# A change to a kernel

A Trainium2 kernel in raw Bass for eight cores. Each change is traced through the code before it is run; then its result is given, and at the end why.

## The inputs

From the reference program:

~~~python
D_MODEL = 1024
BATCH = 16
SEQ = 2048
DEPTH = 2
N_MIXERS = 2
N_HGRN_LAYERS = (DEPTH + N_MIXERS - 1) // N_MIXERS
N_CONV_LAYERS = DEPTH // N_MIXERS
MEM_LEN = 256
HGRN_HEADS = 8
HGRN_DIM = D_MODEL // HGRN_HEADS
HGRN_CHUNK = 64
CONV_WIDTH = 31
XATTN_HEADS = 4
XATTN_DIM = D_MODEL // XATTN_HEADS
D_FF = 2816
RMS_EPS = 1e-6
LN_EPS = 1e-5
kernel_name = "hgrn2_conformer_conv_interleaved_macaron_memxattn"
def setup_inputs(seed: int = 0) -> dict:
    key = jax.random.key(seed)
    ks = iter(jax.random.split(key, 40))
    D, F, L = D_MODEL, D_FF, DEPTH
    nA, nB = N_HGRN_LAYERS, N_CONV_LAYERS
    def w(shape, fan_in):
        return jax.random.normal(next(ks), shape, jnp.float32) * (fan_in ** -0.5)
    def gain(shape):
        return 1.0 + 0.02 * jax.random.normal(next(ks), shape, jnp.float32)
    def bias(shape):
        return 0.02 * jax.random.normal(next(ks), shape, jnp.float32)
    return {
        "x": jax.random.normal(next(ks), (BATCH, SEQ, D), jnp.float32),
        "mem": jax.random.normal(next(ks), (BATCH, MEM_LEN, D), jnp.float32),
        "ffn1_norm": gain((L, D)),
        "ffn1_w_in": w((L, D, 2 * F), D),
        "ffn1_w_out": w((L, F, D), F),
        "mix_norm": gain((L, D)),
        "hgrn_w_in": w((nA, D, 4 * D), D),
        "hgrn_head_norm": gain((nA, D)),
        "hgrn_w_out": w((nA, D, D), D),
        "hgrn_lb_logits": 0.1 * jax.random.normal(next(ks), (nA + 1, D), jnp.float32),
        "conv_w_in": w((nB, D, 2 * D), D),
        "conv_b_in": bias((nB, 2 * D)),
        "conv_dw": w((nB, CONV_WIDTH, D), CONV_WIDTH),
        "conv_dw_b": bias((nB, D)),
        "conv_ln_g": gain((nB, D)),
        "conv_ln_b": bias((nB, D)),
        "conv_w_out": w((nB, D, D), D),
        "conv_b_out": bias((nB, D)),
        "xattn_norm": gain((L, D)),
        "xattn_wq": w((L, D, D), D),
        "xattn_wkv": w((L, D, 2 * D), D),
        "xattn_wo": w((L, D, D), D),
        "ffn2_norm": gain((L, D)),
        "ffn2_w_in": w((L, D, 2 * F), D),
        "ffn2_w_out": w((L, F, D), F),
        "mem_norm": gain((D,)),
        "final_norm": gain((D,)),
    }
~~~

## The kernel

This version passes the check below. Parts that the changes do not touch are left out, as marked.

~~~python
import math
import numpy as np
import concourse.bass as bass
import concourse.mybir as mybir
from concourse.bass_utils import run_bass_kernel_spmd
F32 = mybir.dt.float32
BF16 = mybir.dt.bfloat16
AF = mybir.ActivationFunctionType
ALU = mybir.AluOpType
D = 1024
KC = 8
FF = 2816
FC = 22
MEM = 256
CW = 31
PAD = 32
N_CORES = 8
RMS_EPS = 1e-6
LN_EPS = 1e-5
# ... lines 20 to 33 left out
class Meter:
# ... lines 35 to 40 left out
    def matmul(self, out, lhsT, rhs, start, stop):
        k = 4.0 if rhs.dtype == F32 else 1.0
        self._set(max(60.0, k * cols(rhs) * 0.4167 + 4), 230.0)
    def transpose(self, out, in_, identity):
        k = 4.0 if in_.dtype == F32 else 1.0
        self._set(max(60.0, k * in_.shape[0] * 0.4167 + 8), 230.0)
    def activation(self, out, in_, func, bias=0.0, scale=1.0, accum_out=None):
        p = sum(0.0 if type(a) in (int, float) else 93.0 for a in (bias, scale))
        q = 0.0 if accum_out is None else 190.0
        self._set(90 + p + q + 0.833 * cols(in_), 180.0, TABLES.get(func, 0))
    def _dve(self, n, rate, fixed=160.0):
        self._set(fixed + n * rate, 90.0)
    def tensor_tensor(self, out, in0, in1, op):
        self._dve(cols(out), 0.52 if narrow(out, in0, in1) else 1.04)
    def scalar_tensor_tensor(self, out, in0, scalar, in1, op0, op1):
        self._dve(cols(out), 1.04, 120.0 if cols(out) <= 128 else 160.0)
    def tensor_scalar(self, out, in0, scalar1, scalar2, op0, op1=None):
        two = 0.5 if onchip(out, in0) else 1.0
        self._dve(cols(out), 1.04 * two * (0.5 if narrow(out, in0) else 1.0))
    def tensor_copy(self, out, in_):
        two = 0.5 if onchip(out, in_) else 1.0
        self._dve(cols(out), 1.04 * two * (0.5 if narrow(out, in_) else 1.0))
    def reciprocal(self, out, in_):
        self._dve(cols(out), 6.25)
# ... lines 65 to 68 left out
    def memset(self, ap, value):
        self._dve(cols(ap), 0.52)
    def affine_select(self, out, in_, pattern, compare_op, fill, base, channel_multiplier):
        self._dve(cols(out), 1.04)
    def dma_start(self, out, in_, allow_slow_non_contiguous=False):
        n = out.shape[0] * cols(out)
        self._set(60.0, 2000.0 + n * 4 / 230.0 + (10000.0 if allow_slow_non_contiguous else 0.0))
# ... lines 76 to 108 left out
class Prog:
# ... lines 110 to 114 left out
        self.place = []
        self.meter = Meter()
    def bank(self, pin=False):
        self.groups.append([])
        self.place.append(0)
        return len(self.groups) - 1
    def unpin(self, b):
        pass
    def op(self, eng, fn, reads=(), writes=(), dma=False):
        idx = len(self.ops)
        deps = set()
        for k in reads:
            w = self.last_w.get(k)
            if w is not None:
                deps.add(w)
        for k in writes:
            w = self.last_w.get(k)
            if w is not None:
                deps.add(w)
            deps.update(self.readers.get(k, ()))
        for k in reads:
            self.readers.setdefault(k, []).append(idx)
        opens = -1
        for k in writes:
            self.last_w[k] = idx
            self.readers[k] = []
        for k in set(reads) | set(writes):
            if k[0] == "ps":
                if not self.groups[k[1]]:
                    opens = k[1]
                self.groups[k[1]].append(idx)
        deps.discard(idx)
        m = self.meter
        fn(m)
        busy, late = m.busy, m.late
        if dma and eng == "pool":
            busy = 900.0
        elif eng == "pool":
            busy *= 2.0
        self.ops.append(dict(eng=eng, fn=fn, deps=deps, dma=dma, signal=False, busy=busy, late=late, table=m.table, opens=opens))
        return idx
# ... lines 156 to 159 left out
        after = [[] for _ in range(n)]
# ... lines 161 to 264 left out
    def emit(self, sems, dma_sems):
# ... lines 266 to 275 left out
        half = len(dma_sems) // 2
        slot_rr = {"sp": 0, "pool": 0}
        for e in ENGS:
            for o in per_eng[e]:
                if o["dma"]:
# ... lines 281 to 284 left out
                    o["sem"] = ("dma", s)
# ... lines 286 to 290 left out
        def semobj(s):
            return dma_sems[s[1]] if s[0] == "dma" else sems[s[1]]
# ... lines 293 to 324 left out
class ABuf:
    def __init__(self, arena, off_bytes, n, dtype):
        esz = 4 if dtype == F32 else 2
        assert off_bytes % 4 == 0
        nb = n * esz
        assert nb % 4 == 0
        self.off = off_bytes
        self.esz = esz
        self.n = n
        a = arena[:, off_bytes // 4:(off_bytes + nb) // 4]
        self.ap = a if dtype == F32 else a.bitcast(BF16)
        assert tuple(self.ap.shape) == (128, n), (self.ap.shape, n)
    def keys(self, lo=0, hi=None):
        hi = self.n if hi is None else hi
        b0 = self.off + lo * self.esz
        b1 = self.off + hi * self.esz
        return [("pg", i) for i in range(b0 // PG, (b1 - 1) // PG + 1)]
class Carver:
    def __init__(self, arena, nbytes):
        self.arena = arena
        self.nbytes = nbytes
        self.off = 0
    base = 0
    def reset(self):
        self.off = self.base
    def take(self, n, dtype):
        esz = 4 if dtype == F32 else 2
        nb = (n * esz + PG - 1) // PG * PG
        assert self.off + nb <= self.nbytes, ("arena overflow", self.off, nb, self.nbytes)
        b = ABuf(self.arena, self.off, n, dtype)
        self.off += nb
        return b
def build(T=2048, NSEQ=2, stages=None, dump=None):
    NT = T // 128
    NB = T // 512
    ALL = ["ffn1_0", "mix_0", "xattn_0", "ffn2_0", "ffn1_1", "mix_1", "xattn_1", "ffn2_1", "final"]
    stages = ALL if stages is None else stages
# ... lines 362 to 364 left out
    x_d = din("x", [NSEQ, T, D])
# ... lines 366 to 373 left out
    hg_lb_d = din("hgrn_lb_logits", [2, D])
    cv_win_d = din("conv_w_in", [1, D, 2 * D])
    cv_bin_d = din("conv_b_in", [1, 2 * D])
    cv_dw_d = din("conv_dw", [1, CW, D])
    cv_dwb_d = din("conv_dw_b", [1, D])
    cv_lng_d = din("conv_ln_g", [1, D])
    cv_lnb_d = din("conv_ln_b", [1, D])
    cv_wout_d = din("conv_w_out", [1, D, D])
    cv_bout_d = din("conv_b_out", [1, D])
    xa_norm_d = din("xattn_norm", [2, D])
    xa_wq_d = din("xattn_wq", [2, D, D])
    xa_wkv_d = din("xattn_wkv", [2, D, 2 * D])
    xa_wo_d = din("xattn_wo", [2, D, D])
    mem_norm_d = din("mem_norm", [D])
    fin_norm_d = din("final_norm", [D])
    y_d = nc.dram_tensor("y", [NSEQ, T, D], F32, kind="ExternalOutput").ap()
    dbg_d = nc.dram_tensor("dbg", [128, 8, 512], F32, kind="ExternalOutput").ap() if dump is not None else None
    HNT_B = KC * T * 2
    ARENA_B = HNT_B + 87 * 1024
    from contextlib import ExitStack
    es = ExitStack()
    with es:
        def sb(name, shape, dt):
            return es.enter_context(nc.sbuf_tensor(name, list(shape), dt))
        h = sb("h", [128, NT, D], F32)
        arena = sb("arena", [128, ARENA_B // 4], F32)
        gB = sb("gB", [128, 2, D], F32)
# ... lines 401 to 414 stand in the diff
        sems = {e: es.enter_context(nc.semaphore("s_" + e)) for e in ENGS}
        dma_sems = [es.enter_context(nc.semaphore("dq%d" % i)) for i in range(24)]
        block = es.enter_context(nc.Block())
        P = Prog()
        CV = Carver(arena, ARENA_B)
        CV.base = HNT_B
        hnT_buf = ABuf(arena, 0, KC * T, BF16)
# ... lines 422 to 429 stand in the diff
        def psb(b):
            return ps[:, P.place[b], :]
        def psb16(b):
            return ps[:, P.place[b], :].bitcast(BF16)
        def load_x_tile(sq, tt, eng="sp", after=()):
# ... lines 435 to 447 stand in the diff
            P.op("sp", lambda e: e.dma_start(out=vecs[:, slot, :], in_=src.rearrange("(c p) -> p c", p=128), allow_slow_non_contiguous=True), reads=["tick"], writes=[("vec", slot)], dma=True)
        def load_vectors():
            load_vec(V_L0, hg_lb_d[0])
            load_vec(V_L1, hg_lb_d[1])
# ... lines 452 to 471 stand in the diff
        ring = [0]
        def norm_stats(src_tile_ap, col, rkeys):
            P.op("act", lambda e: e.activation(out=junk[:], in_=src_tile_ap, func=AF.Square, accum_out=stat[:, 0, col:col + 1]), reads=rkeys, writes=[("ss", col), "junk"])
        def norm_rstd(n):
            P.op("act", lambda e: e.activation(out=stat[:, 1, 0:n], in_=stat[:, 0, 0:n], func=AF.Sqrt, bias=RMS_EPS, scale=1.0 / D), reads=[("ss", c) for c in range(n)], writes=["sd"])
            P.op("dve", lambda e: e.reciprocal(out=stat[:, 2, 0:n], in_=stat[:, 1, 0:n]), reads=["sd"], writes=["rstd"])
        def begin_norm(gain_src):
            g = gslot[0] % 2
            gslot[0] += 1
            load_gain(g, gain_src)
            return g
        def block_rstd(blk):
            c0 = blk * 4
            for tt in range(c0, c0 + 4):
                norm_stats(h[:, tt, :], tt, [("h", tt)])
            P.op("act", lambda e: e.activation(out=stat[:, 1, c0:c0 + 4], in_=stat[:, 0, c0:c0 + 4], func=AF.Sqrt, bias=RMS_EPS, scale=1.0 / D), reads=[("ss", c) for c in range(c0, c0 + 4)], writes=[("sd", blk)])
            P.op("dve", lambda e: e.reciprocal(out=stat[:, 2, c0:c0 + 4], in_=stat[:, 1, c0:c0 + 4]), reads=[("sd", blk)], writes=[("rstd", blk)])
        def norm_block(blk, g, skip_rstd=False):
            if not skip_rstd:
                block_rstd(blk)
            for tt in range(blk * 4, blk * 4 + 4):
                s = tt % 2
                P.op("dve", lambda e, tt=tt, s=s: e.scalar_tensor_tensor(out=hn_tok[:, s, :], in0=h[:, tt, :], scalar=stat[:, 2, tt:tt + 1], in1=gB[:, g, :], op0=ALU.mult, op1=ALU.mult),
                     reads=[("h", tt), ("rstd", blk), ("gB", g)], writes=[("hn_tok", s)])
                b = P.bank()
                for c in range(KC):
                    P.op("pe", lambda e, c=c, s=s, b=b: e.transpose(out=psb16(b)[:, c * 128:(c + 1) * 128], in_=hn_tok[:, s, c * 128:(c + 1) * 128], identity=ident[:]),
                         reads=[("hn_tok", s), "ident"], writes=psk(b))
                P.op("act", lambda e, tt=tt, b=b: e.activation(out=hnT[:, :, tt * 128:(tt + 1) * 128], in_=psb16(b).rearrange("p (c t) -> p c t", t=128), func=AF.Copy), reads=psk(b), writes=[k for c in range(KC) for k in hnT_buf.keys(c * T + tt * 128, c * T + (tt + 1) * 128)])
        fin_stage = [ABuf(arena, ARENA_B - 8192 + i * 4096, D, F32) for i in range(2)]
        fin_i = [0]
        def final_block(blk, g, sq_i):
            for tt in range(blk * 4, blk * 4 + 4):
# ... lines 505 to 507 left out
                P.op("act", lambda e, tt=tt: e.activation(out=stat[:, 1, tt:tt + 1], in_=stat[:, 0, tt:tt + 1], func=AF.Sqrt, bias=RMS_EPS, scale=1.0 / D), reads=[("ss", tt)], writes=[("sdt", tt), ("sd", blk)])
                P.op("dve", lambda e, tt=tt: e.reciprocal(out=stat[:, 2, tt:tt + 1], in_=stat[:, 1, tt:tt + 1]), reads=[("sdt", tt), ("sd", blk)], writes=[("rt", tt), ("rstd", blk)])
                P.op("dve", lambda e, tt=tt, fs=fs: e.scalar_tensor_tensor(out=fs.ap, in0=h[:, tt, :], scalar=stat[:, 2, tt:tt + 1], in1=gB[:, g, :], op0=ALU.mult, op1=ALU.mult),
                     reads=[("h", tt), ("rt", tt), ("rstd", blk), ("gB", g)], writes=fs.keys())
                P.op("sp", lambda e, tt=tt, fs=fs: e.dma_start(out=y_d[sq_i, tt * 128:(tt + 1) * 128, :], in_=fs.ap), reads=fs.keys(), writes=[("y", sq_i, tt)], dma=True)
                if sq_i + 1 < NSEQ:
                    load_x_tile(sq_i + 1, tt)
        def hnT_keys(blk):
            if blk not in hk_cache:
                hk_cache[blk] = [k for c in range(KC) for k in hnT_buf.keys(c * T + blk * 512, c * T + (blk + 1) * 512)]
            return hk_cache[blk]
        hk_cache = {}
        def wload(dst_ap, src_ap, wkeys, after=()):
            P.op("pool", lambda e: e.dma_start(out=dst_ap, in_=src_ap), reads=after, writes=wkeys, dma=True)
        def add_to_h(tt, half, b):
            P.op("dve", lambda e: e.tensor_tensor(out=h[:, tt, half * 512:(half + 1) * 512], in0=psb(b), in1=h[:, tt, half * 512:(half + 1) * 512], op=ALU.add),
                 reads=psk(b) + [("h", tt)], writes=[("h", tt)])
        def emit_ffn(which, layer, hook, middle=None, lead=None):
            win = ffn_win_d[which][layer]
            wout = ffn_wout_d[which][layer]
            CV.reset()
            NW, NO, NA = 5, 5, 3
            wi = [CV.take(KC * 512, BF16) for _ in range(NW)]
            wo = [CV.take(2 * D, BF16) for _ in range(NO)]
            sg = [CV.take(512, BF16) for _ in range(2)]
            act = [CV.take(4 * 512, BF16) for _ in range(NA)]
            NG = FC // 2
            base = ring[0]
# ... lines 536 to 557 left out
            def gateup(g, i, blk, a):
# ... lines 559 to 561 left out
                for j in range(2):
                    q = i * 2 + j
                    bg = P.bank()
# ... lines 565 to 572 left out
            def outproj(pack, blk, a):
# ... lines 574 to 576 left out
                for t4 in range(4):
                    tt = blk * 4 + t4
                    for half in range(2):
                        bo = P.bank()
# ... lines 581 to 605 left out
        def emit_xattn(layer, hook):
# ... lines 607 to 662 left out
            def woproj(blk):
                for t4 in range(4):
                    tt = blk * 4 + t4
                    for half in range(2):
                        b = P.bank()
                        for c in range(KC):
                            P.op("pe", lambda e, b=b, c=c, t4=t4, half=half: e.matmul(psb(b), lhsT=oTv[:, c, t4 * 128:(t4 + 1) * 128], rhs=wov[:, half, c, :], start=(c == 0), stop=(c == KC - 1)),
                                 reads=oT.keys() + wo.keys(), writes=psk(b))
                        add_to_h(tt, half, b)
            pend_hook = [None]
            qproj(0)
            for blk in range(NB):
                def scores(hh, xs):
                    ev = expT[xs].ap.rearrange("p (t n) -> p t n", n=512)
                    for mt in range(2):
                        b = P.bank()
                        for j in range(2):
                            c = 2 * hh + j
                            P.op("pe", lambda e, b=b, j=j, c=c, mt=mt: e.matmul(psb(b), lhsT=kTv[:, c, mt * 128:(mt + 1) * 128], rhs=qTv[:, c, :], start=(j == 0), stop=(j == 1)),
                                 reads=kT.keys() + qT.keys(c * 512, (c + 1) * 512), writes=psk(b))
                        P.op("act", lambda e, b=b, mt=mt, ev=ev: e.activation(out=ev[:, mt, :], in_=psb(b), func=AF.Exp), reads=psk(b), writes=expT[xs].keys(mt * 512, (mt + 1) * 512))
                def attend(hh, xs):
                    ev = expT[xs].ap.rearrange("p (t n) -> p t n", n=512)
                    bd = P.bank()
                    for mt in range(2):
                        P.op("pe", lambda e, bd=bd, mt=mt, ev=ev: e.matmul(psb(bd), lhsT=ones[:], rhs=ev[:, mt, :], start=(mt == 0), stop=(mt == 1)),
                             reads=expT[xs].keys() + ["ones"], writes=psk(bd))
                    P.op("dve", lambda e, bd=bd, xs=xs: e.reciprocal(out=rB[xs].ap, in_=psb(bd)), reads=psk(bd), writes=rB[xs].keys())
                    for j in range(2):
                        c = 2 * hh + j
                        b = P.bank()
                        for mt in range(2):
                            P.op("pe", lambda e, b=b, c=c, mt=mt, ev=ev: e.matmul(psb(b), lhsT=vv[:, mt, c * 128:(c + 1) * 128], rhs=ev[:, mt, :], start=(mt == 0), stop=(mt == 1)),
                                 reads=vsb.keys() + expT[xs].keys(), writes=psk(b))
                        P.op("dve", lambda e, b=b, c=c, xs=xs: e.tensor_tensor(out=oTv[:, c, :], in0=psb(b), in1=rB[xs].ap, op=ALU.mult), reads=psk(b) + rB[xs].keys(), writes=oT.keys(c * 512, (c + 1) * 512))
                scores(0, 0)
                for hh in range(4):
                    if hh + 1 < 4:
                        scores(hh + 1, (hh + 1) % 2)
                    attend(hh, hh % 2)
                if blk + 1 < NB:
                    qproj(blk + 1)
                if pend_hook[0] is not None:
                    hook(pend_hook[0])
                    pend_hook[0] = None
                woproj(blk)
                if hasattr(hook, "pre"):
                    hook.pre(blk)
                pend_hook[0] = blk
# ... lines 712 to 849 stand in the diff
            NWO = 5
            wi = [CV.take(KC * 512, BF16) for _ in range(2)]
            wo = [CV.take(D, BF16) for _ in range(NWO)]
            ogT = [[CV.take(512, BF16) for _ in range(NB)] for _ in range(GH)]
            SQ = [CV.take(512, F32) for _ in range(2)]
            A = [CV.take(512, F32) for _ in range(2)]
            Bf = [CV.take(512, F32) for _ in range(2)]
            Cf = [CV.take(512, F32) for _ in range(2)]
            gs = [CV.take(512, BF16) for _ in range(3)]
            qg = [CV.take(512, BF16) for _ in range(3)]
            vt = [CV.take(512, BF16) for _ in range(3)]
            kg = [CV.take(512, BF16) for _ in range(2)]
            kgt = [CV.take(512, BF16) for _ in range(2)]
            scT = [CV.take(512, BF16) for _ in range(2)]
            U = [CV.take(512, F32) for _ in range(2)]
            Sb = [CV.take(512, BF16) for _ in range(2)]
            sqo = [CV.take(512, BF16) for _ in range(2)]
            rs = [CV.take(512, F32) for _ in range(2)]
            def load_head(hd):
                s = hd % 2
                v = wi[s].ap.rearrange("p (a k n) -> p a k n", a=4, n=128)
                for a in (1, 0, 3, 2):
                    wload(v[:, a], hg_win_d[0][:, a * D + hd * 128:a * D + (hd + 1) * 128].rearrange("(k p) n -> p k n", p=128), wi[s].keys(a * KC * 128, (a + 1) * KC * 128))
            def load_out(hd):
                wload(wo[hd % NWO].ap, hg_wout_d[0][hd * 128:(hd + 1) * 128, :], wo[hd % NWO].keys())
            def quad(buf):
                return buf.ap.rearrange("p (t n) -> p t n", n=128)
            def proj(i):
# ... lines 878 to 880 left out
                v = wi[s].ap.rearrange("p (a k n) -> p a k n", a=4, n=128)
                def grp(a):
                    bb = P.bank()
                    for k in range(KC):
                        P.op("pe", lambda e, k=k: e.matmul(psb(bb), lhsT=v[:, a, k, :], rhs=hnT[:, k, blk * 512:(blk + 1) * 512], start=(k == 0), stop=(k == KC - 1)),
                             reads=wi[s].keys(a * KC * 128, (a + 1) * KC * 128) + hnT_keys(blk), writes=psk(bb))
                    return bb
                bf = grp(1)
                P.op("act", lambda e: e.activation(out=A[t].ap, in_=psb(bf), func=AF.Tanh, scale=-0.5), reads=psk(bf), writes=A[t].keys())
                yield
                bq = grp(0)
                P.op("act", lambda e: e.activation(out=SQ[t].ap, in_=psb(bq), func=AF.Silu), reads=psk(bq), writes=SQ[t].keys())
                bgt = grp(3)
                P.op("act", lambda e: e.activation(out=gs[u].ap, in_=psb(bgt), func=AF.Silu), reads=psk(bgt), writes=gs[u].keys())
                P.op("act", lambda e: e.activation(out=Bf[t].ap, in_=A[t].ap, func=AF.Ln, scale=vecs[:, V_NH, hd:hd + 1], bias=vecs[:, V_BT, hd:hd + 1]), reads=A[t].keys() + [("vec", V_NH), ("vec", V_BT)], writes=Bf[t].keys())
# ... lines 896 to 909 left out
            def rec(i):
# ... lines 911 to 913 left out
                vtv, scTv, kgtv, Uv, Sbv = quad(vt[u]), quad(scT[t]), quad(kgt[t]), quad(U[t]), quad(Sb[t])
# ... lines 915 to 942 left out
                bo = P.bank()
# ... lines 944 to 953 left out
                bs = P.bank()
# ... lines 955 to 1007 left out
        for sq_i in range(NSEQ):
# ... lines 1009 to 1057 left out
            else:
# ... lines 1059 to 1072 left out
                for i, (gsrc, emit_fn) in enumerate(seq_stages):
                    if i + 1 < len(seq_stages):
                        gn = begin_norm(seq_stages[i + 1][0])
# ... lines 1076 to 1087 left out
        def _(e):
            run("sp", e)
        @block.scalar
        def _(e):
            run("act", e)
        @block.vector
        def _(e):
            run("dve", e)
        @block.gpsimd
        def _(e):
            run("pool", e)
        @block.tensor
        def _(e):
# ... lines 1101 to 1106 left out
def kernel(**inputs):
    arrs = {k: np.ascontiguousarray(np.asarray(inputs[k], dtype=np.float32)) for k in _IN_NAMES}
    B, T, _ = arrs["x"].shape
# ... lines 1110 to 1119 left out
~~~

## The check

Each version is built for the chip and then run in the instruction-level simulator with its race detector on. The run must end, and the outputs must be finite and agree with the reference within bounds. A version can fail by a data race, a semaphore race, a deadlock, NaN or inf, wrong values, a read of memory that it has not written, or a refusal by the build. The simulator fills memory that was never written with NaN and refuses most reads of bytes that still belong to an earlier tile.

## Change 1, to the kernel above

~~~diff
--- before.py
+++ after.py
@@ -401,14 +401,14 @@
         hn_tok = sb("hn_tok", [128, 2, D], BF16)
         junk = sb("junk", [128, D], BF16)
         ident = sb("ident", [128, 128], BF16)
-        identf = sb("identf", [128, 128], F32)
         ones = sb("ones", [128, 128], BF16)
-        onesf = sb("onesf", [128, 128], F32)
         maskT = sb("maskT", [128, 128], BF16)
         rmask = sb("rmask", [128, 512], F32)
         stat = sb("stat", [128, 3, 32], F32)
         vecs = sb("vecs", [128, 16, 8], F32)
-        dwT = sb("dwT", [128, KC, CW], F32)
+        dwS = sb("dwS", [128, D // 32, 36], BF16)
+        mask32 = sb("mask32", [128, 32], BF16)
+        lst = sb("lst", [128, 6, 16], F32)
         memnT = sb("memnT", [128, KC, MEM], BF16)
         eg = sb("eg", [128, 3, 4], F32)
         ps = es.enter_context(nc.psum_tensor("ps", [128, 8, 512], F32))
@@ -422,8 +422,12 @@
         hnT = hnT_buf.ap.rearrange("p (c t) -> p c t", t=T)
         memt_buf = ABuf(arena, ARENA_B - 8192, 2 * D, F32)
         memt = memt_buf.ap.rearrange("p (t d) -> p t d", d=D)
-        dwtok_buf = ABuf(arena, ARENA_B - 8192 - 4096, D, F32)
-        dwtok = dwtok_buf.ap[0:CW, :]
+        dwrep_buf = ABuf(arena, ARENA_B - 8192, 4 * D, BF16)
+        dwrep = dwrep_buf.ap[0:CW, :].rearrange("p (g q c) -> p g q c", q=4, c=32)
+        idf_buf = ABuf(arena, ARENA_B - 8192, 128, F32)
+        identf = idf_buf.ap
+        onf_buf = ABuf(arena, ARENA_B - 8192 + 512, 128, F32)
+        onesf = onf_buf.ap
         V_LB, V_OML, V_NOML, V_HN, V_BA, V_BG, V_DWB, V_LNG, V_LNB, V_L0, V_L1, V_BT, V_NH, V_LC = range(14)
         def psk(b):
             return [("ps", b)]
@@ -435,13 +439,16 @@
             P.op(eng, lambda e: e.dma_start(out=h[:, tt, :], in_=x_d[sq, tt * 128:(tt + 1) * 128, :]), reads=after, writes=[("h", tt), ("landed", sq, tt)], dma=True)
         for tt in range(4):
             load_x_tile(0, tt)
-        P.op("pool", lambda e: e.memset(identf[:], 0.0), writes=["identf"])
-        P.op("pool", lambda e: e.affine_select(out=identf[:], in_=identf[:], pattern=[[-1, 128]], compare_op=ALU.not_equal, fill=1.0, base=0, channel_multiplier=1), reads=["identf"], writes=["identf"])
-        P.op("pool", lambda e: e.tensor_copy(out=ident[:], in_=identf[:]), reads=["identf"], writes=["ident"])
-        P.op("pool", lambda e: e.memset(onesf[:], 1.0), writes=["onesf"])
-        P.op("pool", lambda e: e.tensor_copy(out=ones[:], in_=onesf[:]), reads=["onesf"], writes=["ones"])
-        P.op("pool", lambda e: e.affine_select(out=onesf[:], in_=onesf[:], pattern=[[1, 128]], compare_op=ALU.is_ge, fill=0.0, base=0, channel_multiplier=-1), reads=["onesf"], writes=["onesf"])
-        P.op("pool", lambda e: e.tensor_copy(out=maskT[:], in_=onesf[:]), reads=["onesf"], writes=["maskT"])
+        P.op("pool", lambda e: e.memset(identf[:], 0.0), writes=idf_buf.keys())
+        P.op("pool", lambda e: e.affine_select(out=identf[:], in_=identf[:], pattern=[[-1, 128]], compare_op=ALU.not_equal, fill=1.0, base=0, channel_multiplier=1), reads=idf_buf.keys(), writes=idf_buf.keys())
+        P.op("pool", lambda e: e.tensor_copy(out=ident[:], in_=identf[:]), reads=idf_buf.keys(), writes=["ident"])
+        P.op("pool", lambda e: e.memset(onesf[:], 1.0), writes=onf_buf.keys())
+        P.op("pool", lambda e: e.tensor_copy(out=ones[:], in_=onesf[:]), reads=onf_buf.keys(), writes=["ones"])
+        P.op("pool", lambda e: e.affine_select(out=onesf[:], in_=onesf[:], pattern=[[1, 128]], compare_op=ALU.is_ge, fill=0.0, base=0, channel_multiplier=-1), reads=onf_buf.keys(), writes=onf_buf.keys())
+        P.op("pool", lambda e: e.tensor_copy(out=maskT[:], in_=onesf[:]), reads=onf_buf.keys(), writes=["maskT"])
+        for q in range(4):
+            P.op("pool", lambda e, q=q: e.tensor_copy(out=mask32[32 * q:32 * q + 32, :], in_=ident[32 * q:32 * q + 32, 32 * q:32 * q + 32]), reads=["ident"], writes=["mask32"])
+        P.op("pool", lambda e: e.memset(dwS[:], 0.0), writes=["dwS"])
         P.op("pool", lambda e: e.memset(rmask[:], 1.0), writes=["rmask"])
         P.op("pool", lambda e: e.memset(rmask[:].rearrange("p (c t) -> p c t", t=128)[:, :, 0:1], 0.0), reads=["rmask"], writes=["rmask"])
         def load_vec(slot, src):
@@ -452,20 +459,19 @@
             load_vec(V_HN, hg_hn_d[0])
             load_vec(V_BA, cv_bin_d[0, 0:D])
             load_vec(V_BG, cv_bin_d[0, D:2 * D])
-            load_vec(V_DWB, cv_dwb_d[0])
-            load_vec(V_LNG, cv_lng_d[0])
-            load_vec(V_LNB, cv_lnb_d[0])
             P.op("dve", lambda e: e.tensor_tensor(out=vecs[:, V_LB, :], in0=vecs[:, V_L0, :], in1=vecs[:, V_L1, :], op=ALU.subtract), reads=[("vec", V_L0), ("vec", V_L1)], writes=[("vec", V_LB)])
             P.op("act", lambda e: e.activation(out=vecs[:, V_LB, :], in_=vecs[:, V_LB, :], func=AF.Sigmoid), reads=[("vec", V_LB)], writes=[("vec", V_LB)])
             P.op("dve", lambda e: e.tensor_scalar(out=vecs[:, V_OML, :], in0=vecs[:, V_LB, :], scalar1=-1.0, scalar2=1.0, op0=ALU.mult, op1=ALU.add), reads=[("vec", V_LB)], writes=[("vec", V_OML)])
             P.op("dve", lambda e: e.tensor_scalar(out=vecs[:, V_NH, :], in0=vecs[:, V_OML, :], scalar1=-0.5, scalar2=None, op0=ALU.mult), reads=[("vec", V_OML)], writes=[("vec", V_NH)])
             P.op("dve", lambda e: e.tensor_tensor(out=vecs[:, V_BT, :], in0=vecs[:, V_LB, :], in1=vecs[:, V_NH, :], op=ALU.subtract), reads=[("vec", V_LB), ("vec", V_NH)], writes=[("vec", V_BT)])
             P.op("act", lambda e: e.activation(out=vecs[:, V_LC, :], in_=vecs[:, V_OML, :], func=AF.Ln, scale=0.5), reads=[("vec", V_OML)], writes=[("vec", V_LC)])
-            P.op("sp", lambda e: e.dma_start(out=dwtok[:], in_=cv_dw_d[0]), reads=["tick"], writes=dwtok_buf.keys(), dma=True)
+            for q in range(4):
+                P.op("pool", lambda e, q=q: e.dma_start(out=dwrep[:, :, q, :], in_=cv_dw_d[0].rearrange("j (g c) -> j g c", c=32)), reads=["tick"] + (["dwr0"] if q else []), writes=(["dwr0"] if not q else []) + [("dwr", q)] + (dwrep_buf.keys() if not q else []), dma=True)
             b0 = P.bank()
-            for c in range(KC):
-                P.op("pe", lambda e, c=c: e.transpose(out=ps[:, P.place[b0], c * 32:c * 32 + CW], in_=dwtok[:, c * 128:(c + 1) * 128], identity=identf[0:CW, 0:CW]), reads=dwtok_buf.keys() + ["identf"], writes=psk(b0))
-            P.op("dve", lambda e: e.tensor_copy(out=dwT[:], in_=ps[:, P.place[b0], 0:256].rearrange("p (c j) -> p c j", j=32)[:, :, 0:CW]), reads=psk(b0), writes=["dwT"])
+            for g in range(D // 32):
+                P.op("pe", lambda e, g=g: e.transpose(out=psb16(b0)[:, g * 32:g * 32 + CW + 1][:, 0:CW], in_=dwrep_buf.ap[0:CW, g * 128:(g + 1) * 128], identity=ident[0:CW, 0:CW]), reads=dwrep_buf.keys() + [("dwr", q) for q in range(4)] + ["ident"], writes=psk(b0))
+            for q in range(4):
+                P.op("dve", lambda e, q=q: e.tensor_copy(out=dwS[32 * q:32 * q + 32, :, 5 - q:5 - q + CW], in_=psb16(b0)[32 * q:32 * q + 32, 0:1024].rearrange("p (g j) -> p g j", j=32)[:, :, 0:CW]), reads=psk(b0), writes=["dwS"])
         def load_gain(slot, src):
             P.op("sp", lambda e: e.dma_start(out=gB[:, slot, :], in_=src.partition_broadcast(128)), writes=[("gB", slot)], dma=True)
         gslot = [0]
@@ -712,138 +718,141 @@
             hook(pend_hook[0])
         def emit_conv(hook):
             CV.reset()
-            TP = T + PAD
-            uT = CV.take(KC * TP, BF16)
+            NQ = T // 4
+            NG32 = D // 32
+            PADQ = 8
+            U2 = CV.take(NB * 4 * D, F32)
+            u2v = U2.ap.rearrange("p (b q c) -> p b q c", q=4, c=D)
+            mark = CV.off
+            wi = [CV.take(KC * 256, BF16) for _ in range(2)]
+            sg = [CV.take(512, BF16) for _ in range(2)]
+            uT = CV.take(T, BF16)
+            U = CV.take(4 * (NQ + PADQ), BF16)
+            bd = [CV.take(36 * 32, BF16) for _ in range(2)]
+            CV.off = mark
             wout = CV.take(KC * D, BF16)
-            mark = CV.off
-            wi = [CV.take(KC * 256, BF16) for _ in range(3)]
-            sg = [CV.take(512, BF16) for _ in range(2)]
-            CV.off = mark
-            dg = [CV.take(CW * 128, BF16) for _ in range(2)]
-            u2b = [CV.take(512, BF16) for _ in range(2)]
-            sq = [CV.take(512, BF16) for _ in range(2)]
-            nrm = [CV.take(512, F32) for _ in range(2)]
-            CH = Carver(arena, HNT_B) if HNT_B >= 31 * 1024 else CV
-            u2 = CH.take(KC * 512, F32)
-            yT = CH.take(KC * 512, BF16)
-            meanB = CH.take(512, F32)
-            rstdB = CH.take(512, F32)
-            tmpB = CH.take(512, F32)
-            uTv = uT.ap.rearrange("p (c t) -> p c t", t=TP)
+            lnb = CV.take(D, F32)
+            y = CV.take(D, BF16)
+            yT_last = ABuf(arena, HNT_B, KC * 512, BF16)
             woutv = wout.ap.rearrange("p (f k n) -> p f k n", f=2, n=512)
-            u2v = u2.ap.rearrange("p (c n) -> p c n", n=512)
-            yTv = yT.ap.rearrange("p (c n) -> p c n", n=512)
-            P.op("pool", lambda e: e.memset(uTv[:, :, 0:PAD], 0.0), writes=uT.keys())
-            g = gslot[0] % 2
+            uTv = uT.ap.rearrange("p (q t) -> p q t", q=4)
+            Uv = U.ap.rearrange("p (g t) -> p g t", t=NQ + PADQ)
+            def u2_keys(b, q, lo, hi):
+                o = (b * 4 + q) * D
+                return U2.keys(o + lo, o + hi)
+            def Uk(g):
+                return [("U", g, q) for q in range(4)]
+            P.op("pool", lambda e: e.memset(Uv[:, :, 0:PADQ], 0.0), writes=U.keys() + [k for g in range(4) for k in Uk(g)])
+            gn = (gslot[0] - 1) % 2
+            ga = gslot[0] % 2
             gslot[0] += 1
-            load_gain(g, cv_bout_d[0])
+            load_gain(gn, cv_bout_d[0])
+            load_gain(ga, cv_dwb_d[0])
             def bout_add(tt):
-                P.op("pool", lambda e: e.tensor_tensor(out=h[:, tt, :], in0=h[:, tt, :], in1=gB[:, g, :], op=ALU.add), reads=[("h", tt), ("gB", g)], writes=[("h", tt)])
+                P.op("pool", lambda e: e.tensor_tensor(out=h[:, tt, :], in0=h[:, tt, :], in1=gB[:, gn, :], op=ALU.add), reads=[("h", tt), ("gB", gn)], writes=[("h", tt)])
             def load_wi(c):
-                s = c % 3
+                s = c % 2
                 v = wi[s].ap.rearrange("p (a k n) -> p a k n", a=2, n=128)
+                wload(v[:, 1], cv_win_d[0][:, D + c * 128:D + (c + 1) * 128].rearrange("(k p) n -> p k n", p=128), wi[s].keys(KC * 128, 2 * KC * 128))
                 wload(v[:, 0], cv_win_d[0][:, c * 128:(c + 1) * 128].rearrange("(k p) n -> p k n", p=128), wi[s].keys(0, KC * 128))
-                wload(v[:, 1], cv_win_d[0][:, D + c * 128:D + (c + 1) * 128].rearrange("(k p) n -> p k n", p=128), wi[s].keys(KC * 128, 2 * KC * 128))
             load_wi(0)
             load_wi(1)
-            si = [0]
-            for c in range(KC):
+            def glu(c):
+                v = wi[c % 2].ap.rearrange("p (a k n) -> p a k n", a=2, n=128)
+                for blk in range(NB):
+                    bg = P.bank()
+                    ba = P.bank()
+                    for (bb, a) in ((bg, 1), (ba, 0)):
+                        for k in range(KC):
+                            P.op("pe", lambda e, bb=bb, a=a, k=k, v=v, blk=blk: e.matmul(psb(bb), lhsT=v[:, a, k, :], rhs=hnT[:, k, blk * 512:(blk + 1) * 512], start=(k == 0), stop=(k == KC - 1)),
+                                 reads=wi[c % 2].keys(a * KC * 128, (a + 1) * KC * 128) + hnT_keys(blk), writes=psk(bb))
+                    s = blk % 2
+                    P.op("act", lambda e, bg=bg, s=s, c=c: e.activation(out=sg[s].ap, in_=psb(bg), func=AF.Sigmoid, bias=vecs[:, V_BG, c:c + 1]), reads=psk(bg) + [("vec", V_BG)], writes=sg[s].keys())
+                    P.op("dve", lambda e, ba=ba, s=s, c=c, blk=blk: e.scalar_tensor_tensor(out=uTv[:, :, blk * 128:(blk + 1) * 128].rearrange("p q t -> p t q"), in0=psb(ba).rearrange("p (t q) -> p t q", q=4), scalar=vecs[:, V_BA, c:c + 1], in1=sg[s].ap.rearrange("p (t q) -> p t q", q=4), op0=ALU.add, op1=ALU.mult),
+                         reads=psk(ba) + sg[s].keys() + [("vec", V_BA)], writes=[("uT", blk)] + (uT.keys() if c == 0 else []))
+                for g in range(4):
+                    for q in range(4):
+                        P.op("sp", lambda e, g=g, q=q: e.dma_start(out=Uv[32 * q:32 * q + 32, g, PADQ:PADQ + NQ], in_=uTv[32 * g:32 * g + 32, q, :]), reads=uT.keys() + [("uT", blk) for blk in range(NB)], writes=[("U", g, q)], dma=True)
                 if c + 2 < KC:
                     load_wi(c + 2)
-                for tt in range(c * NT // KC, (c + 1) * NT // KC):
-                    bout_add(tt)
-                v = wi[c % 3].ap.rearrange("p (a k n) -> p a k n", a=2, n=128)
-                for blk in range(NB):
-                    ba = P.bank()
-                    bg = P.bank()
-                    for (bb, a) in ((ba, 0), (bg, 1)):
-                        for k in range(KC):
-                            P.op("pe", lambda e, bb=bb, a=a, k=k, v=v, blk=blk: e.matmul(psb(bb), lhsT=v[:, a, k, :], rhs=hnT[:, k, blk * 512:(blk + 1) * 512], start=(k == 0), stop=(k == KC - 1)),
-                                 reads=wi[c % 3].keys() + hnT_keys(blk), writes=psk(bb))
-                    s = si[0] % 2
-                    si[0] += 1
-                    P.op("act", lambda e, bg=bg, s=s, c=c: e.activation(out=sg[s].ap, in_=psb(bg), func=AF.Sigmoid, bias=vecs[:, V_BG, c:c + 1]), reads=psk(bg) + [("vec", V_BG)], writes=sg[s].keys())
-                    lo = c * TP + PAD + blk * 512
-                    P.op("dve", lambda e, ba=ba, s=s, c=c, blk=blk: e.scalar_tensor_tensor(out=uTv[:, c, PAD + blk * 512:PAD + (blk + 1) * 512], in0=psb(ba), scalar=vecs[:, V_BA, c:c + 1], in1=sg[s].ap, op0=ALU.add, op1=ALU.mult),
-                         reads=psk(ba) + sg[s].keys() + [("vec", V_BA)], writes=uT.keys(lo, lo + 512))
+            def build_band(gi):
+                s = gi % 2
+                v = bd[s].ap.rearrange("p (i c) -> p i c", c=32)
+                P.op("pool", lambda e: e.tensor_tensor(out=v, in0=mask32[:, None, :].to_broadcast([128, 36, 32]), in1=dwS[:, gi, :, None].to_broadcast([128, 36, 32]), op=ALU.mult),
+                     reads=["mask32", "dwS"], writes=bd[s].keys())
+            def conv(c):
+                for g in range(4):
+                    gi = 4 * c + g
+                    s = gi % 2
+                    v = bd[s].ap
+                    b = P.bank()
+                    for blk in range(NB):
+                        for d in range(9):
+                            P.op("pe", lambda e, b=b, blk=blk, d=d, g=g, v=v: e.matmul(ps[:, P.place[b], blk * 128:(blk + 1) * 128], lhsT=Uv[:, g, blk * 128 + d:blk * 128 + d + 128], rhs=v[:, d * 128:(d + 1) * 128], start=(d == 0), stop=(d == 8)),
+                                 reads=bd[s].keys() + U.keys() + Uk(g), writes=psk(b))
+                    P.op("dve", lambda e, b=b, gi=gi: e.tensor_tensor(out=U2.ap.rearrange("p (a c) -> p a c", c=D)[:, :, gi * 32:(gi + 1) * 32], in0=psb(b).rearrange("p (a c) -> p a c", c=32), in1=gB[:, ga, None, gi * 32:(gi + 1) * 32].to_broadcast([128, 16, 32]), op=ALU.add),
+                         reads=psk(b) + [("gB", ga)], writes=[k for a in range(16) for k in U2.keys(a * D + gi * 32, a * D + (gi + 1) * 32)])
+                    if gi + 2 < NG32:
+                        build_band(gi + 2)
+            def stats(b, part):
+                lo, hi = ((0, 768), (768, D))[part]
+                for q in range(4):
+                    a = b * 4 + q
+                    P.op("act", lambda e, b=b, q=q, a=a: e.activation(out=junk[:, lo:hi], in_=u2v[:, b, q, lo:hi], func=AF.Copy, accum_out=lst[:, part, a:a + 1]), reads=u2_keys(b, q, lo, hi), writes=["junk", ("lsum", part, a)])
+                    P.op("act", lambda e, b=b, q=q, a=a: e.activation(out=junk[:, lo:hi], in_=u2v[:, b, q, lo:hi], func=AF.Square, accum_out=lst[:, 2 + part, a:a + 1]), reads=u2_keys(b, q, lo, hi), writes=["junk", ("lsq", part, a)])
+            def moments(b):
+                sl = slice(b * 4, b * 4 + 4)
+                ks = [(n, p, b * 4 + q) for n in ("lsum", "lsq") for p in range(2) for q in range(4)]
+                P.op("dve", lambda e: e.tensor_tensor(out=lst[:, 0:4:2, sl], in0=lst[:, 0:4:2, sl], in1=lst[:, 1:4:2, sl], op=ALU.add), reads=ks, writes=ks)
+                P.op("dve", lambda e: e.tensor_scalar(out=lst[:, 0:4:2, sl], in0=lst[:, 0:4:2, sl], scalar1=1.0 / D, scalar2=None, op0=ALU.mult), reads=ks, writes=ks + [("lmean", b)])
+                P.op("dve", lambda e: e.tensor_tensor(out=lst[:, 1, sl], in0=lst[:, 0, sl], in1=lst[:, 0, sl], op=ALU.mult), reads=ks, writes=ks)
+                P.op("dve", lambda e: e.tensor_tensor(out=lst[:, 3, sl], in0=lst[:, 2, sl], in1=lst[:, 1, sl], op=ALU.subtract), reads=ks, writes=ks)
+                P.op("act", lambda e: e.activation(out=lst[:, 4, sl], in_=lst[:, 3, sl], func=AF.Sqrt, bias=LN_EPS), reads=ks, writes=[("lsd", b)])
+                P.op("dve", lambda e: e.reciprocal(out=lst[:, 5, sl], in_=lst[:, 4, sl]), reads=[("lsd", b)], writes=[("lrs", b)])
+            for gi in range(2):
+                build_band(gi)
+            glu(0)
+            for c in range(KC):
+                if c + 1 < KC:
+                    glu(c + 1)
+                    for tt in range(c * 16 // 7, (c + 1) * 16 // 7):
+                        bout_add(tt)
+                conv(c)
+                if c == 5:
+                    for b in range(NB):
+                        stats(b, 0)
             for hf in range(2):
                 wload(woutv[:, hf], cv_wout_d[0][:, hf * 512:(hf + 1) * 512].rearrange("(k p) n -> p k n", p=128), wout.keys(hf * KC * 512, (hf + 1) * KC * 512))
-            di = [0]
-            def conv_outproj(blk):
+            P.op("sp", lambda e: e.dma_start(out=lnb.ap, in_=cv_lnb_d[0].partition_broadcast(128)), writes=lnb.keys(), dma=True)
+            load_gain(ga, cv_lng_d[0])
+            load_gain(gn, xa_norm_d[1])
+            for b in range(NB):
+                stats(b, 1)
+                moments(b)
+                slot = (3, 2, 3, None)[b]
+                if slot is None:
+                    yTv, yk = yT_last.ap.rearrange("p (c n) -> p c n", n=512), yT_last.keys()
+                else:
+                    yTv, yk = hnT[:, :, slot * 512:(slot + 1) * 512], hnT_keys(slot)
+                for q in range(4):
+                    a = b * 4 + q
+                    uk = u2_keys(b, q, 0, D)
+                    P.op("dve", lambda e, b=b, q=q, a=a: e.scalar_tensor_tensor(out=u2v[:, b, q, :], in0=u2v[:, b, q, :], scalar=lst[:, 0, a:a + 1], in1=gB[:, ga, :], op0=ALU.subtract, op1=ALU.mult), reads=uk + [("lmean", b), ("gB", ga)], writes=uk)
+                    P.op("pool" if q < 3 else "dve", lambda e, b=b, q=q, a=a: e.scalar_tensor_tensor(out=u2v[:, b, q, :], in0=u2v[:, b, q, :], scalar=lst[:, 5, a:a + 1], in1=lnb.ap, op0=ALU.mult, op1=ALU.add), reads=uk + lnb.keys() + [("lrs", b)], writes=uk)
+                    P.op("act", lambda e, b=b, q=q: e.activation(out=y.ap, in_=u2v[:, b, q, :], func=AF.Silu), reads=uk, writes=y.keys())
+                    bt = P.bank()
+                    for c in range(KC):
+                        P.op("pe", lambda e, c=c, bt=bt: e.transpose(out=psb16(bt)[:, c * 128:(c + 1) * 128], in_=y.ap[:, c * 128:(c + 1) * 128], identity=ident[:]), reads=y.keys() + ["ident"], writes=psk(bt))
+                    P.op("dve", lambda e, bt=bt, q=q, yTv=yTv: e.tensor_copy(out=yTv.rearrange("p c (t r) -> p c t r", r=4)[:, :, :, 3 - q], in_=psb16(bt).rearrange("p (c t) -> p c t", t=128)), reads=psk(bt), writes=yk)
                 for t4 in range(4):
-                    tt = blk * 4 + t4
+                    tt = b * 4 + t4
                     for half in range(2):
-                        b = P.bank()
+                        bo = P.bank()
                         for c in range(KC):
-                            P.op("pe", lambda e, b=b, c=c, t4=t4, half=half: e.matmul(psb(b), lhsT=yTv[:, c, t4 * 128:(t4 + 1) * 128], rhs=woutv[:, half, c, :], start=(c == 0), stop=(c == KC - 1)),
-                                 reads=yT.keys() + wout.keys(), writes=psk(b))
-                        add_to_h(tt, half, b)
-            pend_out = [None]
-            def build_dg(c):
-                d = di[0] % 2
-                di[0] += 1
-                dgv = dg[d].ap.rearrange("p (j n) -> p j n", n=128)
-                NP_ = 21
-                P.op("pool", lambda e: e.tensor_tensor(out=dgv[:, 0:NP_, :], in0=identf[:, None, :].to_broadcast([128, NP_, 128]), in1=dwT[:, c, 0:NP_, None].to_broadcast([128, NP_, 128]), op=ALU.mult),
-                     reads=["identf", "dwT"], writes=dg[d].keys(0, NP_ * 128))
-                P.op("dve", lambda e: e.tensor_tensor(out=dgv[:, NP_:CW, :], in0=identf[:, None, :].to_broadcast([128, CW - NP_, 128]), in1=dwT[:, c, NP_:CW, None].to_broadcast([128, CW - NP_, 128]), op=ALU.mult),
-                     reads=["identf", "dwT"], writes=dg[d].keys(NP_ * 128, CW * 128))
-                return d, dgv
-            next_dg = [build_dg(0)]
-            def normalize_chunk(c):
-                n = c % 2
-                P.op("dve", lambda e: e.tensor_tensor(out=nrm[n].ap, in0=u2v[:, c, :], in1=meanB.ap, op=ALU.subtract), reads=u2.keys(c * 512, (c + 1) * 512) + meanB.keys(), writes=nrm[n].keys())
-                P.op("dve", lambda e: e.tensor_tensor(out=nrm[n].ap, in0=nrm[n].ap, in1=rstdB.ap, op=ALU.mult), reads=nrm[n].keys() + rstdB.keys(), writes=nrm[n].keys())
-                P.op("dve", lambda e: e.tensor_scalar(out=nrm[n].ap, in0=nrm[n].ap, scalar1=vecs[:, V_LNG, c:c + 1], scalar2=vecs[:, V_LNB, c:c + 1], op0=ALU.mult, op1=ALU.add),
-                     reads=nrm[n].keys() + [("vec", V_LNG), ("vec", V_LNB)], writes=nrm[n].keys())
-                P.op("act", lambda e: e.activation(out=yTv[:, c, :], in_=nrm[n].ap, func=AF.Silu), reads=nrm[n].keys(), writes=yT.keys(c * 512, (c + 1) * 512))
-            for blk in range(NB):
-                bs = P.bank(pin=True)
-                bq = P.bank(pin=True)
-                pend_stats = [None]
-                for c in range(KC):
-                    d, dgv = next_dg[0]
-                    if not (blk == NB - 1 and c == KC - 1):
-                        next_dg[0] = build_dg((c + 1) % KC)
-                    b = P.bank()
-                    off = PAD - (CW - 1)
-                    for j in range(CW):
-                        lo = blk * 512 + j + off
-                        P.op("pe", lambda e, b=b, j=j, c=c, lo=lo, dgv=dgv: e.matmul(psb(b), lhsT=dgv[:, j, :], rhs=uTv[:, c, lo:lo + 512], start=(j == 0), stop=(j == CW - 1)),
-                             reads=dg[d].keys() + uT.keys(c * TP + lo, c * TP + lo + 512), writes=psk(b))
-                    if pend_out[0] is not None:
-                        normalize_chunk(c)
-                    P.op("dve", lambda e, b=b, c=c: e.tensor_scalar(out=u2v[:, c, :], in0=psb(b), scalar1=vecs[:, V_DWB, c:c + 1], scalar2=None, op0=ALU.add), reads=psk(b) + [("vec", V_DWB)], writes=u2.keys(c * 512, (c + 1) * 512))
-                    P.op("act", lambda e, c=c, d=d: e.activation(out=u2b[d].ap, in_=u2v[:, c, :], func=AF.Copy), reads=u2.keys(c * 512, (c + 1) * 512), writes=u2b[d].keys())
-                    P.op("act", lambda e, c=c, d=d: e.activation(out=sq[d].ap, in_=u2v[:, c, :], func=AF.Square), reads=u2.keys(c * 512, (c + 1) * 512), writes=sq[d].keys())
-                    if pend_out[0] is not None and c == KC - 1:
-                        conv_outproj(pend_out[0])
-                        pend_out[0] = None
-                    def stats_mm(bs=bs, bq=bq, c=c, d=d):
-                        P.op("pe", lambda e: e.matmul(psb(bs), lhsT=ones[:], rhs=u2b[d].ap, start=(c == 0), stop=(c == KC - 1)), reads=u2b[d].keys() + ["ones"], writes=psk(bs))
-                        P.op("pe", lambda e: e.matmul(psb(bq), lhsT=ones[:], rhs=sq[d].ap, start=(c == 0), stop=(c == KC - 1)), reads=sq[d].keys() + ["ones"], writes=psk(bq))
-                    if pend_stats[0] is not None:
-                        pend_stats[0]()
-                    pend_stats[0] = stats_mm
-                pend_stats[0]()
-                P.op("act", lambda e, bs=bs: e.activation(out=meanB.ap, in_=psb(bs), func=AF.Copy, scale=1.0 / D), reads=psk(bs), writes=meanB.keys())
-                P.op("dve", lambda e: e.tensor_tensor(out=tmpB.ap, in0=meanB.ap, in1=meanB.ap, op=ALU.mult), reads=meanB.keys(), writes=tmpB.keys())
-                P.op("dve", lambda e, bq=bq: e.scalar_tensor_tensor(out=tmpB.ap, in0=psb(bq), scalar=1.0 / D, in1=tmpB.ap, op0=ALU.mult, op1=ALU.subtract), reads=psk(bq) + tmpB.keys(), writes=tmpB.keys())
-                P.unpin(bs)
-                P.unpin(bq)
-                P.op("act", lambda e: e.activation(out=tmpB.ap, in_=tmpB.ap, func=AF.Sqrt, bias=LN_EPS), reads=tmpB.keys(), writes=tmpB.keys())
-                P.op("dve", lambda e: e.reciprocal(out=rstdB.ap, in_=tmpB.ap), reads=tmpB.keys(), writes=rstdB.keys())
-                pend_out[0] = blk
-            if hasattr(hook, "pre"):
-                for blk in range(NB - 1):
-                    hook.pre(blk)
-            for c in range(KC):
-                normalize_chunk(c)
-            conv_outproj(pend_out[0])
-            if hasattr(hook, "pre"):
-                hook.pre(NB - 1)
-            for blk in range(NB):
-                hook(blk)
+                            P.op("pe", lambda e, bo=bo, c=c, t4=t4, half=half, yTv=yTv: e.matmul(psb(bo), lhsT=yTv[:, c, t4 * 128:(t4 + 1) * 128], rhs=woutv[:, half, c, :], start=(c == 0), stop=(c == KC - 1)),
+                                 reads=yk + wout.keys(half * KC * 512, (half + 1) * KC * 512), writes=psk(bo))
+                        add_to_h(tt, half, bo)
+                hook(b)
         def emit_hgrn(hook):
             CV.reset()
             GH = 4
~~~

### Trace

1. The hunks in diff order.
 - SBUF names: `identf`, `onesf` and `dwT` leave; `dwS`, `mask32` and `lst` enter.
 - Arena aliases: `dwtok` becomes `dwrep` in the last 8192 bytes; `identf` and `onesf` move into that same area.
 - Setup: page keys replace the string keys, and `mask32` and a zeroed `dwS` are built on pool.
 - `load_vectors`: three vector loads go; four casting DMAs, 32 transposes and four PSUM copies fill `dwS`.
 - `emit_conv`: rewritten with `U2`, `wi`, `sg`, `uT`, `U`, `bd`, then `wout`, `lnb`, `y`, `yT_last`. New functions include `glu`, `conv`, `stats` and `moments`, and the `hook.pre` calls go.

2. SBUF total in bytes per partition: h 65536, arena 32768+89088=121856, gB 8192, hn_tok 4096, junk 2048, ident, ones and maskT 768, rmask 2048, stat 384, vecs 512, dwS 2304, mask32 64, lst 384, memnT 4096, eg 48. The sum is 212336. The Trainium skill's SBUF page gives about 208 KiB usable. It fits with about 500 bytes left.

3. Arena in `emit_conv`, limit 89088. U2 65536, wi 8192 (73728), sg 2048 (75776), uT 4096 (79872), U 4*520*2=4160 (84032), bd 2*2304 (88640). `PG` is left out. With 256-byte pages U takes 4352 and the total is 88832, which fits; with 512 it is 89600, which does not. The printed lines do not settle this. The second layout is 65536+16384+4096+2048=88064 and fits.

4. Does the alias at `ARENA_B - 8192` lose the identity before it is read? `ident`, `ones` and `maskT` are copied out on pool with `reads=idf_buf.keys()` or `onf_buf.keys()`. The first `dwrep` DMA has `dwrep_buf.keys()` in its writes, so it waits for those readers. DMAs q=1..3 read "dwr0" and so follow q=0. The transposes read all four `("dwr", q)` keys and the pages, so a later page writer waits for them. This closes.

5. Taps. The DMA output is [31, 32, 32] and so is the source; the fp32 to bf16 cast is issued from pool, as the cast needs. Each transpose is [31,128] to [128,31] at column g*32, and the last ends at 1023 inside one 2 KiB bank. The Trainium skill's PSUM page says that an odd count of 2-byte elements zeroes the next half-word; that is column g*32+31, which the copy's `[:, :, 0:CW]` skips. Copy q=0 fills 5..35 and q=3 fills 2..32 of 36. The remainder is zero from the memset. This closes.

6. Band arithmetic. Row 32q+c of `dwS` at index i holds tap i-5+q. Matmul d reads `U` at index t+d, which is time 4(t+d-8)+q, against columns i=4d+r. For output time 4t+3-r the tap needed is 4d+r+q-5, the same number. The final copy uses `3 - q` as the residue, which matches. Four groups of 128 columns run one after another in one bank, each finished before the next `start`, so clearing the bits harms none. The formula is right if `U` holds the chunk that is being convolved.

7. What does `U` hold at each `conv`? `U = CV.take(4 * (NQ + PADQ), BF16)` has 4 groups of 520 and no slot index. Its groups are the four 32-channel groups of one 128-channel chunk. `glu(c)` ends with `out=Uv[32 * q:32 * q + 32, g, PADQ:PADQ + NQ]`, whatever c is.

8. The driver by hand. Before the loop, `glu(0)` records 16 DMAs that put chunk 0 in `U`. At c=0, `if c + 1 < KC: glu(c + 1)` records chunk 1's GLU and 16 DMAs onto the same bytes, and only then comes `conv(0)`. In `Prog.op`, chunk 1's DMAs set `last_w[("U", g, q)]`. The matmuls of `conv(0)` carry `reads=bd[s].keys() + U.keys() + Uk(g)`, so they depend on chunk 1's DMAs. They multiply chunk 1's activations by taps gi=0..3, which are chunk 0's.

9. Could the scheduler place `conv(0)` ahead of those DMAs? No: the recorded read-after-write edge points from chunk 1's DMA to the matmul. Middle trip c=3: `glu(4)` fills `U`, and `conv(3)` uses chunk 4 with groups 12..15. At c=6, `conv(6)` reads chunk 7. At c=7 there is no further `glu`, so `conv(7)` reads chunk 7 correctly. Seven of eight chunks of `U2` are wrong, and chunk 0 is never convolved.

10. Is this ordered or a race? DMA to DMA on `("U", g, q)` is write-after-write; matmul to the following DMA is write-after-read through the readers. Every pair is ordered, and all data is finite and written. The memset covers index 0..7 of every group and the DMAs cover 8..519. The outcome is a deterministic wrong operand, without a race or NaN from this place.

11. `uT` reuse: only c=0 writes `uT.keys()`, but later writes carry `("uT", blk)`, and the DMAs read both. `wout` over those pages waits for every DMA listed as reader. `lnb` over `U` waits for the matmuls through `U.keys()`. `bd` alternates by gi and `build_band(gi + 2)` follows the readers of slot gi. These close.

12. `gB`: `gn` holds the output bias for `bout_add`, whose ranges c*16//7 cover tiles 0..15 over c=0..6; xattn_norm is then reloaded before any `hook(b)`. `ga` goes from the depthwise bias to the LN gain after the last `conv`. This closes.

13. The `yT` places are hnT block 3, 2, 3, then the first 8192 bytes of `U2`. `hook(0..2)` write blocks 0..2, each after its readers by keys. `yT_last` overlays `U2` of b=0, already consumed. The variance is E[x²]-mean², from sums over 0..767 and 768..1023, so it stays valid for the wrong data as well.

14. The removed `hook.pre` calls depend on the hook's body, which is left out. New pool `scalar_tensor_tensor` operands are all in SBUF, so no PSUM rule is touched; the Trainium skill does not say more about that form on pool.

15. Weighing: the single `U` overwritten by `glu(c + 1)` before `conv(c)` is certain on every schedule. Each conv-mixer output is normalised over channels that are mostly computed from the wrong chunk, then added to `h` at normal size, far beyond rounding. The page size and the pool instruction form are only possible build refusals. The forecast is a run that ends with finite, wrong outputs.

Verdict before the run: it gives wrong values (chance of passing: 3 in 100).

### Result

The version was refused by the build.

~~~text
ValueError: I-18734: Engine Pool is invalid for TensorScalarPtr instruction. Must be DVE. A scalar_tensor_tensor runs only on the Vector engine (DVE), and the compiler refuses the program. Use nc.vector.scalar_tensor_tensor
  line 1105, in build: @block.gpsimd
  line 1107, in _: run("pool", e)
  line 313, in run: ins = o["fn"](eng)
  line 841, in <lambda>: P.op("pool" if q < 3 else "dve", lambda e, b=b, q=q, a=a: e.scalar_tensor_tensor(out=u2v[:, b, q, :], in0=u2v[:, b, q, :], scalar=lst[:, 5, a:a + 1], in1=lnb.ap, op0=ALU.mult, op1=ALU.add), reads=uk + lnb.keys() + [("lrs", b)], writes=uk)
~~~

## Trying a fix

The message says that the Pool engine may not run `scalar_tensor_tensor`, which belongs to DVE. Line 841, new in `emit_conv`, chooses its engine with `"pool" if q < 3 else "dve"`, so residues 0 to 2 of every block go to pool. Step 14 passed over this form. No other printed `scalar_tensor_tensor` goes to pool. The same arithmetic on "dve" is enough. Behind the refusal stands a value fault, which steps 7 to 9 found: `glu(c + 1)` refills the single `U` before `conv(c)` reads it. The page-rounded layout has no room for a second `U` of 4160 bytes. The repair therefore moves the 16 DMAs into `spread()`, recorded after `conv(c)`, while the projection of chunk c+1 stays ahead of it.

~~~diff
--- before.py
+++ after.py
@@ -771,9 +771,10 @@
                     P.op("dve", lambda e, ba=ba, s=s, c=c, blk=blk: e.scalar_tensor_tensor(out=uTv[:, :, blk * 128:(blk + 1) * 128].rearrange("p q t -> p t q"), in0=psb(ba).rearrange("p (t q) -> p t q", q=4), scalar=vecs[:, V_BA, c:c + 1], in1=sg[s].ap.rearrange("p (t q) -> p t q", q=4), op0=ALU.add, op1=ALU.mult),
                          reads=psk(ba) + sg[s].keys() + [("vec", V_BA)], writes=[("uT", blk)] + (uT.keys() if c == 0 else []))
+                if c + 2 < KC:
+                    load_wi(c + 2)
+            def spread():
                 for g in range(4):
                     for q in range(4):
                         P.op("sp", lambda e, g=g, q=q: e.dma_start(out=Uv[32 * q:32 * q + 32, g, PADQ:PADQ + NQ], in_=uTv[32 * g:32 * g + 32, q, :]), reads=uT.keys() + [("uT", blk) for blk in range(NB)], writes=[("U", g, q)], dma=True)
-                if c + 2 < KC:
-                    load_wi(c + 2)
             def build_band(gi):
                 s = gi % 2
@@ -813,4 +814,5 @@
                 build_band(gi)
             glu(0)
+            spread()
             for c in range(KC):
                 if c + 1 < KC:
@@ -819,4 +821,6 @@
                         bout_add(tt)
                 conv(c)
+                if c + 1 < KC:
+                    spread()
                 if c == 5:
                     for b in range(NB):
@@ -839,5 +843,5 @@
                     uk = u2_keys(b, q, 0, D)
                     P.op("dve", lambda e, b=b, q=q, a=a: e.scalar_tensor_tensor(out=u2v[:, b, q, :], in0=u2v[:, b, q, :], scalar=lst[:, 0, a:a + 1], in1=gB[:, ga, :], op0=ALU.subtract, op1=ALU.mult), reads=uk + [("lmean", b), ("gB", ga)], writes=uk)
-                    P.op("pool" if q < 3 else "dve", lambda e, b=b, q=q, a=a: e.scalar_tensor_tensor(out=u2v[:, b, q, :], in0=u2v[:, b, q, :], scalar=lst[:, 5, a:a + 1], in1=lnb.ap, op0=ALU.mult, op1=ALU.add), reads=uk + lnb.keys() + [("lrs", b)], writes=uk)
+                    P.op("dve", lambda e, b=b, q=q, a=a: e.scalar_tensor_tensor(out=u2v[:, b, q, :], in0=u2v[:, b, q, :], scalar=lst[:, 5, a:a + 1], in1=lnb.ap, op0=ALU.mult, op1=ALU.add), reads=uk + lnb.keys() + [("lrs", b)], writes=uk)
                     P.op("act", lambda e, b=b, q=q: e.activation(out=y.ap, in_=u2v[:, b, q, :], func=AF.Silu), reads=uk, writes=y.keys())
                     bt = P.bank()
~~~

Every `scalar_tensor_tensor` is now on DVE. `U` holds chunk c at `conv(c)`: the next DMAs wait for its matmuls through `("U", g, q)`, and `glu(c + 1)` waits through `("uT", blk)` for the DMAs that read chunk c. No buffer is added, and the carving passed before the refusal. What remains open is the unseen hook body, which may need the dropped `hook.pre`, and the tensor stream, which is not yet emitted. The run should pass. Chance of passing: 77 in 100.

The patched version failed with a data race.

~~~text
RaceCondition: Serialization hazard (Pool instruction with Q7 core 2 reading SBUF partitions 32-47 then Pool instruction with Q7 core 0 reading SBUF partitions 32-47): the earlier instruction is Pool instruction #12 and engine Pool is only synchronized with Pool instructions through #11 when the current instruction issues; two Q7 cores both reading, or both writing, the same 16 SBUF partitions at the same time can corrupt data and hang the Pool engine (seen on trn2 hardware). Make the Pool engine wait for the earlier instruction's completion before it issues the current one.
Earlier instruction:
I-17845 :  PL TensorCopy out=[dt.bfloat16@maskT_set:[[128, 128], [1, 128]]] in=[dt.float32@arena_set+28544:[[30464, 128], [1, 128]]]  update:S[s_pool]++1
Current instruction:
[cut]
~~~

### A second try, on top of the first

The engine refusal is gone, and a Pool race that it hid now shows. Instruction #12 is the copy into `maskT`, over all 128 partitions, so core 2 reads partitions 32-47. Pool is synchronised only through #11. The current instruction is cut. By the code it is the new `mask32` copy of q=1, which starts at partition 32: Q7 cores count from the operand's start, so core 0 reads 32-47. Key "ident" names no edge to the `maskT` copy, since the two share no key. The q=2 and q=3 copies have the same slip. A repair must keep shifted starts off Pool or make Pool wait. The four copies go to DVE, which has no Q7 split; no other printed Pool compute starts past partition 0. The dropped `hook.pre`, on which the unseen hook likely relies, is also called again.

~~~diff
--- before.py
+++ after.py
@@ -448,5 +448,5 @@
         P.op("pool", lambda e: e.tensor_copy(out=maskT[:], in_=onesf[:]), reads=onf_buf.keys(), writes=["maskT"])
         for q in range(4):
-            P.op("pool", lambda e, q=q: e.tensor_copy(out=mask32[32 * q:32 * q + 32, :], in_=ident[32 * q:32 * q + 32, 32 * q:32 * q + 32]), reads=["ident"], writes=["mask32"])
+            P.op("dve", lambda e, q=q: e.tensor_copy(out=mask32[32 * q:32 * q + 32, :], in_=ident[32 * q:32 * q + 32, 32 * q:32 * q + 32]), reads=["ident"], writes=["mask32"])
         P.op("pool", lambda e: e.memset(dwS[:], 0.0), writes=["dwS"])
         P.op("pool", lambda e: e.memset(rmask[:], 1.0), writes=["rmask"])
@@ -857,4 +857,6 @@
                                  reads=yk + wout.keys(half * KC * 512, (half + 1) * KC * 512), writes=psk(bo))
                         add_to_h(tt, half, bo)
+                if hasattr(hook, "pre"):
+                    hook.pre(b)
                 hook(b)
         def emit_hgrn(hook):
~~~

The shifted copies leave Pool, so no core 0 meets another core's partitions there. DVE waits for `ident`, and `build_band` waits for `mask32`, through their keys. `hook.pre(b)` comes after all eight `add_to_h` of block b, as in `emit_xattn`, and at worst repeats a statistic. No space is added. The detector stopped at the first race, early in setup, so a later race or a wrong value in the new conv could still show; none was found on paper. Chance of passing: 77 in 100.

The patched version passed the check.

The run confirms the three mends together: DVE for the scale and shift, `spread()` after `conv(c)`, and DVE for the `mask32` copies. It tests none alone, and the patched version was not run on a chip. `hook.pre(b)` guesses at a left-out hook body, so its need is unproven. That it at worst repeats a statistic rests on the same left-out lines. The patch cures the faults. It gives up Pool's share of the scale and shift and of building `mask32`.

## Why change 1 failed

The rule that decides the refusal comes from the message: the form belongs to the Vector engine alone. Before the change every printed use of it was on "dve", so the rule never came into play. Operand memory, keys and order play no part in it.

The refusal hid a race, whose rule is another one. In a Pool compute instruction the Q7 cores are counted from the operand's start partition. The Trainium skill's GPSIMD page adds that consecutive Pool instructions are no barrier between the cores. Two instructions with different start partitions can thus put two cores on the same 16 partitions at once, a hazard that is real on trn2 even where both only read. Before the change the printed Pool compute instructions all started at partition 0, so each core kept to its own partitions.

On a chip. The build refuses this version, so no program exists and nothing reaches a chip.

The trace in hindsight. Step 14 went wrong. It had the right instruction, "New pool `scalar_tensor_tensor` operands are all in SBUF", and tested only the memory. Step 15 then ranked the form as a merely possible refusal and forecast a run that ends, which was false. In the printed lines of the kernel before the change, Pool is given `memset`, `affine_select`, `tensor_copy`, `tensor_tensor` and DMAs. That made the new pairing the first thing to doubt, since a build refusal precedes any value.

Step 1 lists `mask32` as built on pool, and no step asks at which partition its four copies start. The race of the second message lay there.

Steps 7 to 9 name a value fault that the printed order supports. No run showed it, because the refusal came first and the first patch already moved the DMAs. The patched version lacks it.

Step 11 is incomplete. `wout` ends at 81920 and so also covers the first 2048 bytes of `U`, and `lnb` reaches past `U` into `bd`. The page keys read by the matmuls order both.

To carry over. When a change records an instruction on an engine that never issued it in the passing kernel, check that the engine accepts that instruction form before checking operands and order. `scalar_tensor_tensor` is refused on Pool, while the `tensor_tensor` forms that this kernel gives to Pool build. For a Pool compute instruction that starts past partition 0, also check which Q7 core meets which partitions, and whether Pool waits for its earlier instructions there.
